# A change to a kernel

A Trainium2 kernel in raw Bass. Each change is traced through the code before it is run; then its result is given, and at the end why.

## The inputs

From the reference program:

~~~python
D_MODEL = 1024
BATCH = 1
SEQ = 256
DEPTH = 2
GRID_W = 64
CTX_LEN = 256
F_GROUPS = 4
F_GROUP_DIM = D_MODEL // 8
F_WIDTH = F_GROUPS * F_GROUP_DIM
HEAD_DIM = 64
N_HEADS = (D_MODEL // 2) // HEAD_DIM
N_KV_HEADS = N_HEADS // 4
GQ = N_HEADS // N_KV_HEADS
Q_WIDTH = N_HEADS * HEAD_DIM
KV_WIDTH = N_KV_HEADS * HEAD_DIM
KV_START = F_WIDTH + Q_WIDTH
MIX_IN = F_WIDTH + Q_WIDTH + 2 * KV_WIDTH
MIX_OUT = F_WIDTH + Q_WIDTH
Q_BLOCK = 128
ROPE_THETA = 10000.0
AXIS_ROT_DIM = HEAD_DIM // 2
ATTN_SCALE = HEAD_DIM ** -0.5
D_INNER = 2 * D_MODEL
SSM_HEAD_DIM = 64
N_SSM_HEADS = D_INNER // SSM_HEAD_DIM
N_GROUPS = 4
HEADS_PER_GROUP = N_SSM_HEADS // N_GROUPS
D_STATE = 128
D_CONV = 5
CONV_PAD = D_CONV // 2
CONV_DIM = D_INNER + 2 * N_GROUPS * D_STATE
SSM_IN = D_INNER + CONV_DIM + 2 * N_SSM_HEADS
CHUNK = 128
DT_MIN = 0.001
DT_MAX = 0.1
A_MIN = 1.0
A_MAX = 16.0
D_FF = 2816
N_EXPERTS = 8
TOP_K = 2
D_FF_EXPERT = 3584
N_EVEN = (DEPTH + 1) // 2
N_ODD = DEPTH // 2
~~~

The reference program's inputs, by name, type and shape:

~~~text
x: float32 [1, 256, 1024]
c: float32 [1, 1024]
ctx: float32 [1, 256, 1024]
c_ctx: float32 [1024]
ada_w: float32 [2, 1024, 6144]
ada_b: float32 [2, 6144]
norm_w: float32 [2, 4, 1024]
mix_in_w: float32 [1, 1024, 1280]
q_norm_w: float32 [1, 64]
k_norm_w: float32 [1, 64]
mix_out_w: float32 [1, 1024, 1024]
ffn_gu_w: float32 [1, 1024, 5632]
ffn_down_w: float32 [1, 2816, 1024]
ssm_in_w: float32 [1, 1024, 5184]
ssm_conv_w: float32 [1, 5, 3072]
ssm_conv_b: float32 [1, 3072]
ssm_dt_bias: float32 [1, 2, 32]
ssm_a_log: float32 [1, 2, 32]
ssm_d: float32 [1, 32]
ssm_norm_w: float32 [1, 2048]
ssm_out_w: float32 [1, 2048, 1024]
router_w: float32 [1, 1024, 8]
moe_gu_w: float32 [1, 8, 1024, 7168]
moe_down_w: float32 [1, 8, 3584, 1024]
~~~

## The kernel

This version passes the check below. Parts that the changes do not touch are left out, as marked.

~~~python
from contextlib import ExitStack
import numpy as np
import concourse.bass as bass
from concourse import mybir
P = 128
D_MODEL = 1024
SEQ = 256
CTX_LEN = 256
GRID_W = 64
F_GROUPS = 4
F_GROUP_DIM = D_MODEL // 8
F_WIDTH = F_GROUPS * F_GROUP_DIM
# ... lines 13 to 20 left out
N_GROUPS = 4
# ... lines 22 to 30 left out
KC = D_MODEL // P
LAT, CTX = (0, 1), (2, 3)
NBLK = 4
# ... lines 34 to 36 left out
SPL = 4
UCOL = 256
# ... lines 39 to 42 left out
U_MIXOUT = D_MODEL // UCOL
FFN_STEPS = D_FF // UCOL
FFN_CHUNKS = 2 * FFN_STEPS
FFN_SLOTS = 2
MCOL = 512
MOE_STEPS = D_FF_EXPERT // MCOL
MOE_UNITS = 6 * MOE_STEPS
MOE_PIECES = 2 * MOE_UNITS
GROUP_UNITS = 5
# ... lines 52 to 55 left out
S_GRP = S_DT + 1
S_SSMOUT = S_GRP + N_GROUPS * GROUP_UNITS
S_MOE = S_SSMOUT + 2 * U_MIXOUT
CAP = 128
C_ID, C_ONE, C_TF, C_TB, C_ST, C_IO, C_I8, C_SEL = 0, 128, 256, 384, 512, 640, 768, 776
N_CONST = 784
V_ADAB, V_CONVB, V_NORM, V_SNORM, V_C, V_CC, V_CONVW = 0, 96, 120, 184, 200, 208, 216
# ... lines 63 to 69 left out
AX = mybir.AxisListType
# ... lines 71 to 104 left out
    first = np.concatenate([pos, ch, rope], axis=1).astype(np.float32)
    return c, first
N_FIRST = 4 * SEQ + 2 * P + 128
def build(nc, A, out):
    es = ExitStack()
    with es:
        def sb(name, shape, dt=F32):
            return es.enter_context(nc.sbuf_tensor(name, shape, dt))
        def sem(name):
            return es.enter_context(nc.semaphore(name))
        bank = [es.enter_context(nc.psum_tensor(f"bank{i}", [P, 512], F32)) for i in range(8)]
# ... lines 116 to 120 left out
        hth = sb("hth", [P, 2, 512], F32R)
        htl = sb("htl", [P, 2, 512], F32R)
        xres = sb("xres", [P, 2, D_MODEL])
        con = sb("con", [P, N_CONST])
        cols = sb("cols", [P, N_COLS])
        ada = sb("ada", [P, 2, 48, 2])
        moda = sb("moda", [P, 4, KC, 2])
        gatec = sb("gatec", [P, 4, KC, 2])
        sc = sb("sc", [P, KC, 32])
        ss = sb("ss", [P, 32])
        rms = sb("rms", [P, 32])
        rstd = sb("rstd", [P, 32])
        epsc = sb("epsc", [P, 1])
        AR = 18592
        ar = sb("ar", [P, AR])
        xh = xh_t[:, :].rearrange("p (k n) -> p k n", k=KC)
        xl = xl_t[:, :].rearrange("p (k n) -> p k n", k=KC)
        xh16 = xh_t[:, :].rearrange("p (k n) -> p k n", k=16)
        xl16 = xl_t[:, :].rearrange("p (k n) -> p k n", k=16)
        ident = con[:, C_ID:C_ID + P]
        ones = con[:, C_ONE:C_ONE + P]
        tri = [con[:, C_TF:C_TF + P], con[:, C_TB:C_TB + P]]
        strict = con[:, C_ST:C_ST + P]
        iota = con[:, C_IO:C_IO + P]
        iota8 = con[:, C_I8:C_I8 + 8]
# ... lines 146 to 149 left out
            def take(self, n):
                a = self.mem[:, self.at:self.at + n]
                self.at += n
                assert self.at <= self.size, self.at
                return a
        def v3(a, k):
            return a.rearrange("p (k n) -> p k n", k=k)
# ... lines 157 to 159 left out
        xn = [m0.take(D_MODEL) for _ in range(2)]
        t32 = m0.take(D_MODEL)
        t32b = ar[:, AR - D_MODEL:]
        px = v3(m0.take(NBLK * MIX_IN), NBLK)
        first = m0.take(N_FIRST)
# ... lines 165 to 228 left out
        ce = [s0.take(512) for _ in range(2)]
        hst = [[s0.take(512), s0.take(512)], [s0.take(512), sx.take(512)]]
        ssg2 = sx.take(256)
        aT, selr = hth[:, 1, 0:256], htl[:, 1, 0:64]
        o0 = Arena(0)
# ... lines 234 to 258 stand in the diff
        posm2 = v3(o0.take(16), 2)
        gd, ge, gs, g1, g2 = (o0.take(2) for _ in range(5))
        most_f = o0.take(1)
        first_cap, row_of, pick = (v3(o0.take(16), 2) for _ in range(3))
        w1, w2, r1, r2 = (o0.take(2) for _ in range(4))
# ... lines 264 to 266 left out
        cnt = sb("cnt", [P, 9], I32)
        raw_landed = [sem(f"raw_landed{i}") for i in range(RAW)]
        hi_ready, lo_ready, piece_used = sem("hi_ready"), sem("lo_ready"), sem("piece_used")
        m_hi, m_lo, m_used = sem("m_hi"), sem("m_lo"), sem("m_used")
        ada_used, ada_part, ada_col, ada_done = (sem(n) for n in ("ada_used", "ada_part", "ada_col", "ada_done"))
        ld_x, ld_ctx, ld_con, ld_first, ld_vec, ld_qkw, ld_ssm, ld_rw = (
# ... lines 273 to 276 left out
        n_ss, n_rms, n_rstd, xn_ready, xt_done, xmod_done, xsplit_hi, xsplit_done = (
            sem(n) for n in ("n_ss", "n_rms", "n_rstd", "xn_ready", "xt_done", "xmod_done", "xsplit_hi", "xsplit_done"))
        lin_evac = sem("lin_evac")
# ... lines 280 to 284 left out
        grow_t, grow_ready = sem("grow_t"), sem("grow_ready")
        po_ss, po_rms, po_rstd, po_t, po_done = (sem(n) for n in ("po_ss", "po_rms", "po_rstd", "po_t", "po_done"))
        sil_done, h_done, ht_t, ht_hi, ht_lo, y_evac = (
# ... lines 288 to 290 left out
        dt_rows, dt_cols = sem("dt_rows"), sem("dt_cols")
        dt_v, dt_e, dt_a, dt_t, dt_x = (sem(n) for n in ("dt_v", "dt_e", "dt_a", "dt_t", "dt_x"))
        pr_first = sem("pr_first")
        pr_copy, cv_v, cv_acc, cv_out, tr_t, tr_copy, cb_t, cb_m = (
            sem(n) for n in ("pr_copy", "cv_v", "cv_acc", "cv_out", "tr_t", "tr_copy", "cb_t", "cb_m"))
        zs_done = sem("zs_done")
        xe_ready, st_t, st_v, st_done = (sem(n) for n in ("xe_ready", "st_t", "st_v", "st_done"))
        xdt_ready, bc_t, ce_exp, sg_ready, mt_exp, mt_ready, ce_ready, yy_t = (
            sem(n) for n in ("xdt_ready", "bc_t", "ce_exp", "sg_ready", "mt_exp", "mt_ready", "ce_ready", "yy_t"))
        gy_v, gy_done, gq_done, gn_t, gn_copy, gn_rms, gn_rstd, gf_v, gf_hi, gf_done = (
            sem(n) for n in ("gy_v", "gy_done", "gq_done", "gn_t", "gn_copy", "gn_rms", "gn_rstd", "gf_v", "gf_hi", "gf_done"))
# ... lines 302 to 308 stand in the diff
        ssg = [st1, st2, ssg2, sc[:, :, :].rearrange("p k n -> p (k n)")]
        def unit_of_split(s):
            return 2 * ADA_FIRST + s if s < S_MIXOUT else s + 2 * N_ADA + U_MIXIN % 2
        def unit_of_ada(a):
            return 2 * a if a < ADA_FIRST else 2 * a + U_MIXIN + U_MIXIN % 2
        U_MOE = unit_of_split(S_MOE)
        def wcols(w, c0, n):
            return w.rearrange("(t p) n -> p t n", p=P)[:, :, c0:c0 + n]
# ... lines 317 to 323 left out
        def raw_ada(a):
            s = slot(unit_of_ada(a))
            return raw[:, s:s + 2, :].rearrange("p s n -> p (s n)").rearrange("p (t n) -> p t n", t=KC)
        def rawv(u, t):
            return raw[:, slot(u), :].rearrange("p (t n) -> p t n", t=t)
        order_moe = moe_order(MOE_STEPS)
        def pos_of(order):
# ... lines 331 to 336 stand in the diff
        POSTS = ([(0, b // 2, b) for b in range(4)] + [(1, b // 2, b) for b in range(4)] +
                 [(2, 0, b) for b in range(2)] + [(3, 0, b) for b in range(2)])
        GROWS = [(0, 0), (0, 1), (1, 0), (1, 1), (2, 0), (3, 0)]
        def grow_tile(r):
            return grow[r] if r < 4 else mgrow[r - 4]
# ... lines 342 to 347 left out
        def post_src(n):
# ... lines 349 to 357 stand in the diff
        AT_SCALE = HEAD_DIM ** -0.5
# ... lines 359 to 394 left out
        LIN_MIXOUT = U_MIXIN * NBLK
        LIN_SSMOUT = LIN_MIXOUT + 2 * NBLK
# ... lines 397 to 409 left out
        P_MOE = 2 * S_MOE
# ... lines 411 to 414 left out
        C_MOE, Y_MOE = FFN_CHUNKS, 8
# ... lines 416 to 422 left out
        def _(sp):
# ... lines 424 to 439 left out
            def load(u, kind, n, dst, src):
                free(u)
                sp.dma_start(dst, src).then_inc(raw_landed[slot(u)], 16)
                owner[slot(u)] = (kind, n)
# ... lines 444 to 450 left out
            def load_cols(s, w, c0, n=UCOL):
                u = unit_of_split(s)
                load(u, "split", s, rawv(u, 8)[:, :, 0:n], wcols(w, c0, n))
# ... lines 454 to 464 left out
            for i in range(2 * U_MIXOUT):
                half, kh = divmod(i % U_MIXOUT, 2)
# ... lines 467 to 480 left out
            for n, (kind, g, i) in enumerate(ssd_order):
# ... lines 482 to 484 left out
                if kind == "bc":
                    u = unit_of_split(s)
                    load(u, "split", s, rawv(u, 8)[:, :, 0:P], wcols(w_in, b0 + g * P, P))
                    sp.dma_start(rawv(u, 8)[:, :, P:2 * P], wcols(w_in, c0 + g * P, P)).then_inc(raw_landed[slot(u)], 16)
                else:
                    load_cols(s, w_in, (x0 if kind == "x" else 0) + g * 512 + i * UCOL)
                if n == 2:
                    sp.wait_ge(xsplit_done, N_SSM + 4)
                    for dst, src in ((dbias, A["ssm_dt_bias"].rearrange("l d h -> (l d h)")),
                                     (arow, A["ssm_a_log"].rearrange("l d h -> (l d h)")),
# ... lines 495 to 506 stand in the diff
                gu = A["moe_gu_w"][0][bass.ds(e, 1)].rearrange("o k n -> (o k) n")
                dn = A["moe_down_w"][0][bass.ds(e, 1)].rearrange("o k n -> (o k) n")
                for i, (k, j, h) in enumerate(order_moe):
                    u = U_MOE + i
                    if keep and i == 2 * RAW:
                        sp.wait_ge(y_evac, Y_MOE + 2 * it)
                        sp.dma_start(moe_rows.rearrange("(e p) n -> e p n", p=P)[bass.ds(e - 1, 1)].rearrange("o p n -> (o p) n"),
                                     yexp).then_inc(rows_out, 16)
# ... lines 515 to 546 left out
        def _(pool):
# ... lines 548 to 625 left out
        def _(pe):
            mm = pe.matmul
            def tok3(o, a_hi, a_lo, w_hi, w_lo, first, last, group=True):
                kw = {} if group else {"skip_group_check": True}
                mm(o, a_hi, w_hi, start=first, stop=False, **kw)
                mm(o, a_hi, w_lo, start=False, stop=False, **kw)
                return mm(o, a_lo, w_hi, start=False, stop=last, **kw)
            def wpart(p, t, n, off=0, width=None):
                a = t * n + off
                return hi[:, p % SPL, a:a + (width or n)], lo[:, p % SPL, a:a + (width or n)]
# ... lines 636 to 658 left out
            def norm_t(n):
                pe.wait_ge(xn_ready, n + 1)
                if n >= 2:
                    pe.wait_ge(xmod_done, n - 1)
                for k in range(KC):
                    m = pe.transpose(norm_bank(n, k), xn_of(n)[:, k * P:(k + 1) * P], ident)
                m.then_inc(xt_done, 1)
# ... lines 666 to 950 left out
            def yy(g, q):
                d, hp, _ = unit_heads(g, q)
# ... lines 953 to 959 left out
                for last in (False, True):
                    for b in range(2):
                        x, y_ = (state_of(d, b), ce) if last else (xdt[b], mt)
                        for i in range(2):
                            a = (hp % 2) * SEQ + b * P
                            m = mm(bank[6 + hp // 2][i * 64:i * 64 + 64, a:a + P],
                                   x[:, (2 * hp + i) * 64:(2 * hp + i) * 64 + 64],
                                   y_[q % 2][:, (2 * i + b) * P:(2 * i + b + 1) * P],
# ... lines 968 to 985 stand in the diff
                        proj("z", g - 1, k // 2, k % 2)
                    if k == 6:
                        pe.wait_ge(pr_copy, 2 * N_GROUPS * GROUP_UNITS)
                    if k >= 6:
                        ssm_out((k - 6) // 2, (k - 6) % 2)
# ... lines 991 to 1026 left out
            for g in range(N_GROUPS):
                for k in range(SLOTS):
                    if g > 0:
# ... lines 1030 to 1063 stand in the diff
                ud, cd, td = it * MOE_PIECES, C_MOE + it * MOE_STEPS, it * MOE_STEPS
                for j in range(MOE_STEPS + 2):
                    for kind in ("g", "u") if j < MOE_STEPS else ():
                        o = bank[4 if kind == "g" else 5][:, :]
                        for h in range(2):
# ... lines 1069 to 1074 stand in the diff
                                    pe.wait_ge(m_lo, ud + p + t // 2 + 1)
                                m = tok3(o, xgh[:, k, :], xgl[:, k, :], *mpiece(p + t // 2, t % 2 * MCOL),
                                         first=(k == 0), last=(k == KC - 1))
# ... lines 1078 to 1087 left out
                    if j >= 2:
# ... lines 1089 to 1091 left out
                        for h in range(2):
                            p = 2 * pos_moe[("d", j - 2, h)]
                            for t in range(2):
                                pe.wait_ge(m_lo, ud + p + t + 1)
                                a = (2 * h + t) * P
                                for half in range(2):
                                    m = tok3(bank[half][:, :], hth[:, j % 2, a:a + P], htl[:, j % 2, a:a + P],
                                             *mpiece(p + t, half * 512),
                                             first=(j == 2 and h == 0 and t == 0),
                                             last=(j == MOE_STEPS + 1 and h == 1 and t == 1))
                                m.then_inc(m_used, 1)
            def gather(it):
# ... lines 1104 to 1112 stand in the diff
                    pe.wait_ge(y_evac, 2 * it + Y_MOE + 2)
                    pe.wait_ge(cmb_add, 4 * c + 1)
                for half in range(2):
                    if b == 1:
                        pe.wait_ge(cmb_add, 4 * c + 1 + half + 1)
# ... lines 1118 to 1124 stand in the diff
                        for b in range(2):
                            m = pe.transpose(bank[2][:, b * P:(b + 1) * P], slotg[:, b, :], ident)
                        m.then_inc(gs_t, 1)
# ... lines 1128 to 1139 left out
            with pe.If(most > CAP):
                with pe.Fori(0, N_EXPERTS) as e:
                    n = pe.value_load(cnt[0:1, bass.ds(e, 1)], min_val=0, max_val=2 * P)
                    with pe.If(n > CAP):
# ... lines 1144 to 1146 left out
                            combine(e + N_EXPERTS, e + 1, b)
                    with pe.Else():
# ... lines 1149 to 1155 stand in the diff
        def _(act):
            A_ = act.activation
            spl = [0]
            def hi_piece(p):
                u = unit_of_split(p // 2)
                if p % 2 == 0:
                    act.wait_ge(raw_landed[slot(u)], landed[u])
                if p >= SPL:
                    act.wait_ge(piece_used, p - SPL + 1)
                A_(hi[:, p % SPL, :], raw[:, slot(u), (p % 2) * PIECE:(p % 2 + 1) * PIECE], ACT.Copy
                   ).then_inc(hi_ready, 1)
            def hi_to(n):
                while spl[0] < min(n, P_MOE):
                    if not P_GRP <= spl[0] < P_SSMOUT:
                        hi_piece(spl[0])
                    spl[0] += 1
# ... lines 1172 to 1181 left out
            def own(ins):
                ins.then_inc(astep, 1)
                steps[0] += 1
                act.wait_ge(astep, steps[0])
# ... lines 1186 to 1194 left out
            def norm_a(n):
                if n < 4:
                    act.wait_ge(*((ld_x, 16) if n < 2 else (ld_ctx, 16)))
                else:
                    act.wait_ge(po_done, n - 3)
                if n >= 2:
                    act.wait_ge(xt_done, n - 1)
                if n == 0:
                    act.wait_ge(eps_ready, 1)
                A_(xn_of(n), xblk[NORMS[n][2]], ACT.Square, accum_out=ss[:, n:n + 1]).then_inc(n_ss, 1)
                act.wait_ge(n_ss, n + 1)
                A_(rms[:, n:n + 1], ss[:, n:n + 1], ACT.Sqrt, scale=1.0 / D_MODEL, bias=epsc[:, 0:1]).then_inc(n_rms, 1)
            def norm_b(n):
                m, s, b = NORMS[n]
                act.wait_ge(xt_done, n + 1)
                act.wait_ge(mod_ready, 1 if m == 0 else 8)
                if n >= 2:
                    act.wait_ge(xsplit_done, n - 1)
                a_, b_ = mod_cols(m, s)
                for k in range(KC):
                    i = A_(t32_of(n)[:, k * P:(k + 1) * P], norm_bank(n, k),
                           ACT.Identity, scale=a_[:, k:k + 1], bias=b_[:, k:k + 1])
                i.then_inc(xmod_done, 1)
            def post_a(n):
                A_(pjunk if n < 8 else mpjunk, post_src(n), ACT.Square, accum_out=ss[:, 14 + n:15 + n]).then_inc(po_ss, 1)
                act.wait_ge(po_ss, n + 1)
                A_(rms[:, 14 + n:15 + n], ss[:, 14 + n:15 + n], ACT.Sqrt, scale=1.0 / D_MODEL, bias=epsc[:, 0:1]
                   ).then_inc(po_rms, 1)
# ... lines 1223 to 1290 left out
            def grow_out(r):
                act.wait_ge(grow_t, r + 1)
                for k in range(2):
                    i = A_(grow_tile(r)[:, k * 512:(k + 1) * 512], grow_bank(r, k)[:, :], ACT.Copy)
                i.then_inc(grow_ready, 1)
# ... lines 1296 to 1498 left out
            for k in range(SLOTS):
                project(0, k)
                if k == 8:
                    act.wait_ge(dt_v, 4)
                    A_(aT, bank[3][:, 0:256], ACT.Copy).then_inc(dt_e, 1)
                    A_(cdec[:, :, :], v3(bank[7][:, 0:256], 4), ACT.Exp, scale=-1.0).then_inc(dt_e, 1)
                    A_(eE[:, :, :], v3(st1, 4), ACT.Exp, scale=-1.0).then_inc(dt_e, 1)
            for g in range(N_GROUPS):
                for k in range(SLOTS):
                    if g > 0:
# ... lines 1509 to 1551 stand in the diff
                        if p < MOE_PIECES or after:
                            hi_moe(p, it)
                ud, cd, td = it * MOE_PIECES, C_MOE + it * MOE_STEPS, it * MOE_STEPS
                for j in range(MOE_STEPS + 2):
# ... lines 1556 to 1563 left out
                    if 1 <= j <= MOE_STEPS:
# ... lines 1565 to 1567 left out
                        A_(hth[:, (j - 1) % 2, :], bank[6 + (j - 1) % 2][:, :], ACT.Copy).then_inc(ht_hi, 1)
                    if j == 3 and c is not None:
                        act.wait_ge(gs_t, c + 1)
                        A_(gT[:, :, :], v3(bank[2][:, 0:2 * P], 2), ACT.Copy).then_inc(gT_ready, 1)
# ... lines 1572 to 1576 left out
                act.wait_ge(m_used, (it + 1) * MOE_PIECES)
# ... lines 1578 to 1584 stand in the diff
                expert(e, None, True)
            expert(N_EXPERTS - 1, 0, False)
            most = act.value_load(cnt[0:1, 8:9], min_val=0, max_val=2 * P)
            with act.If(most > CAP):
                with act.Fori(0, N_EXPERTS) as e:
                    n = act.value_load(cnt[0:1, bass.ds(e, 1)], min_val=0, max_val=2 * P)
# ... lines 1591 to 1595 left out
                    with act.Else():
                        it = e + N_EXPERTS
# ... lines 1598 to 1604 stand in the diff
            post_a(10)
            post_a(11)
        @block.vector
        def _(dve):
            TT, TS, STT = dve.tensor_tensor, dve.tensor_scalar, dve.scalar_tensor_tensor
# ... lines 1610 to 1613 left out
            def lo_to(n):
                while spl[0] < min(n, P_MOE):
                    p = spl[0]
                    if P_GRP <= p < P_SSMOUT:
                        dve.wait_ge(g_hi, p - P_GRP + 1)
                    else:
                        dve.wait_ge(hi_ready, p + 1 - (N_GRP if p >= P_SSMOUT else 0))
                    lo_sub(p, slot(unit_of_split(p // 2)), p % 2, lo_ready)
                    spl[0] += 1
            def lo_moe(p, it):
                dve.wait_ge(m_hi, it * MOE_PIECES + p + 1)
                lo_sub(p, slot(U_MOE + p // 2), p % 2, m_lo)
            steps = [0]
            def own(ins):
                ins.then_inc(vstep, 1)
                steps[0] += 1
                dve.wait_ge(vstep, steps[0])
# ... lines 1631 to 1650 left out
            def norm_a(n):
                dve.wait_ge(n_rms, n + 1)
                dve.reciprocal(rstd[:, n:n + 1], rms[:, n:n + 1]).then_inc(n_rstd, 1)
                dve.wait_ge(n_rstd, n + 1)
                TS(xn_of(n), xblk[NORMS[n][2]], rstd[:, n:n + 1], None, ALU.mult).then_inc(xn_ready, 1)
            def norm_b(n):
                b = NORMS[n][2]
                dve.wait_ge(xmod_done, n + 1)
                dve.tensor_copy(xh[:, :, b * P:(b + 1) * P], v3(t32_of(n), KC)).then_inc(xsplit_hi, 1)
                dve.wait_ge(xsplit_hi, n + 1)
                TT(xl[:, :, b * P:(b + 1) * P], v3(t32_of(n), KC), xh[:, :, b * P:(b + 1) * P].bitcast(F32), ALU.subtract
                   ).then_inc(xsplit_done, 1)
            def post(n):
                m, s, b = POSTS[n]
                t = ptmp if n < 8 else mptmp
                dve.wait_ge(po_rms, n + 1)
                dve.reciprocal(rstd[:, 14 + n:15 + n], rms[:, 14 + n:15 + n]).then_inc(po_rstd, 1)
                dve.wait_ge(po_rstd, n + 1)
# ... lines 1669 to 1676 stand in the diff
            ada_take(1)
            norm_a(2)
            norm_a(3)
# ... lines 1680 to 1950 left out
            for k in range(SLOTS):
                project(0, k)
                if k == 7:
# ... lines 1954 to 1956 left out
                    TT(st1, bank[7][:, 0:256], p_, ALU.subtract).then_inc(dt_v, 1)
                if k == 8:
                    dve.wait_ge(dt_e, 3)
                    TT(aT[64:128, :], bank[3][64:128, 0:256], aT[64:128, :].bitcast(F32), ALU.subtract).then_inc(dt_x, 1)
# ... lines 1961 to 1964 left out
            for g in range(N_GROUPS):
# ... lines 1966 to 2031 stand in the diff
                    own(dve.tensor_reduce(r, pick[:, :, :], AX.X, ALU.add))
# ... lines 2033 to 2040 left out
            def add(it, b):
# ... lines 2042 to 2047 left out
            def expert(e, it, c, after):
# ... lines 2049 to 2053 left out
                for j in range(MOE_STEPS + 2):
# ... lines 2055 to 2062 left out
                    if 1 <= j <= MOE_STEPS:
                        dve.wait_ge(ht_hi, td + j)
                        TT(htl[:, (j - 1) % 2, :], bank[6 + (j - 1) % 2][:, :], hth[:, (j - 1) % 2, :].bitcast(F32),
                           ALU.subtract).then_inc(ht_lo, 1)
                    if j == 2 and c is None and isinstance(it, int):
                        rows_of_tokens()
# ... lines 2069 to 2077 stand in the diff
                    if j == MOE_STEPS and after:
                        dve.wait_ge(m_used, ud + 2 * pos_moe[("u", MOE_STEPS - 1, 1)] + 2)
# ... lines 2080 to 2083 left out
                dve.wait_ge(m_used, (it + 1) * MOE_PIECES)
                if after and not isinstance(it, int) or isinstance(c, int):
# ... lines 2086 to 2092 stand in the diff
            expert(N_EXPERTS - 1, N_EXPERTS - 1, 0, False)
            for b in range(2):
                add(0, b)
            most = dve.value_load(cnt[0:1, 8:9], min_val=0, max_val=2 * P)
            with dve.If(most > CAP):
                with dve.Fori(0, N_EXPERTS) as e:
                    n = dve.value_load(cnt[0:1, bass.ds(e, 1)], min_val=0, max_val=2 * P)
                    with dve.If(n > CAP):
# ... lines 2101 to 2105 left out
                        for b in range(2):
                            add(e + 1, b)
                    with dve.Else():
                        it = e + N_EXPERTS
# ... lines 2110 to 2116 stand in the diff
            with dve.Else():
                dve.wait_ge(cmb_add, 5)
                dve.sem_inc(cmb_add, 4 * N_EXPERTS)
            post(10)
            post(11)
# ... lines 2122 to 2124 left out
def kernel(**inputs):
# ... lines 2126 to 2130 left out
    const, first = shape_constants()
# ... lines 2132 to 2140 left out
~~~

## The check

Each version is built for the chip and then run in the instruction-level simulator with its race detector on. The run must end, and the outputs must be finite and agree with the reference within bounds. A version can fail by a data race, a semaphore race, a deadlock, NaN or inf, wrong values, a read of memory that it has not written, or a refusal by the build. The simulator fills memory that was never written with NaN and refuses most reads of bytes that still belong to an earlier tile.

## Change 1, to the kernel above

~~~diff
--- before.py
+++ after.py
@@ -234,25 +234,25 @@
         yout = v3(o0.take(2 * D_MODEL), 2)
         mgrow = [o0.take(D_MODEL) for _ in range(2)]
         mptmp = o0.take(D_MODEL)
-        mxn = [o0.take(D_MODEL) for _ in range(2)]
         mt32, mt32b = o0.take(D_MODEL), o0.take(D_MODEL)
-        mpjunk = mt32b
+        xT = [v3(t, KC) for t in (mt32, mt32b)]
+        mpjunk = o0.take(D_MODEL)
         yexp = o0.take(D_MODEL)
         msg = o0.take(MCOL)
         mhb = [o0.take(MCOL) for _ in range(2)]
         xgh, xgl = (v3(a[:, 0:KC * P], KC) for a in (xh_t, xl_t))
         slot1 = v3(o0.take(256), 2)
-        lgT = o0.take(256)
-        rwh, rwl = (v3(a[:, 0, 0:64], 8) for a in (hth, htl))
         rows2 = v3(o0.take(2 * D_MODEL), 2)
         slotg = v3(o0.take(256), 2)
         gT = v3(o0.take(256), 2)
         rw = v3(o0.take(64), 8)
+        rwa = v3(o0.take(64), 8)
+        lgc = o0.take(8)
         lg = v3(o0.take(16), 2)
         top = v3(o0.take(16), 2)
         idxf = v3(o0.take(16), 2)
-        sel1 = v3(o0.take(16), 2)
-        sel2 = v3(o0.take(16), 2)
+        sel12 = o0.take(32).rearrange("p (b c n) -> p b c n", b=2, c=2)
+        sel1, sel2 = sel12[:, :, 0, :], sel12[:, :, 1, :]
         comb = v3(o0.take(16), 2)
         mask = v3(o0.take(16), 2)
         posm = v3(o0.take(16), 2)
@@ -302,7 +302,9 @@
         lg_t, rt_v, rt_e, rt_t, rt_done = (sem(n) for n in ("lg_t", "rt_v", "rt_e", "rt_t", "rt_done"))
         slot_ready, gat_t, gat_mod, gat_hi, gat_lo, gs_ready, gs_t, gT_ready, cmb_t, cmb_add = (
             sem(n) for n in ("slot_ready", "gat_t", "gat_mod", "gat_hi", "gat_lo", "gs_ready", "gs_t", "gT_ready", "cmb_t", "cmb_add"))
-        rw_hi, rw_lo, lg_rows, lg_copy = (sem(n) for n in ("rw_hi", "rw_lo", "lg_rows", "lg_copy"))
+        rw_scaled, lg_const, rt_cnt = (sem(n) for n in ("rw_scaled", "lg_const", "rt_cnt"))
+        so_half, o_sq, o_ev, ph_t, x_half = (sem(n) for n in ("so_half", "o_sq", "o_ev", "ph_t", "x_half"))
+        rx_t, rx_act, rx_dve = (sem(n) for n in ("rx_t", "rx_act", "rx_dve"))
         stored = sem("stored")
         rows_out, row_ready, rows_in = sem("rows_out"), sem("row_ready"), sem("rows_in")
         vstep, astep = sem("vstep"), sem("astep")
@@ -331,6 +333,9 @@
             return {k: i for i, k in enumerate(order)}
         pos_moe = pos_of(order_moe)
         xblk = [xres[:, 0, :], xres[:, 1, :], xctx[:, 0, :], xctx[:, 1, :]]
+        SSM_OUT = ((0, 0), (1, 0), (0, 1), (1, 1), (2, 0), (2, 1), (3, 0), (3, 1))
+        def out_bank(b, half):
+            return bank[2 * half + b]
         NORMS = ([(0, b // 2, b) for b in range(4)] + [(1, b // 2, b) for b in range(4)] +
                  [(2, b // 2, b) for b in range(4)] + [(3, 0, b) for b in range(2)])
         N_MLP, N_SSM, N_MOE = 4, 8, 12
@@ -349,9 +354,9 @@
             b = POSTS[n][2]
             return y[:, b, :] if n < 8 else yout[:, b, :]
         def xn_of(n):
-            return mxn[n % 2] if n >= N_MOE else xn[n % 2]
+            return xn[n % 2]
         def t32_of(n):
-            return (mt32, mt32b)[n % 2] if n >= N_MOE else (t32, t32b)[n % 2]
+            return (t32, t32b)[n % 2]
         def mod_cols(m, s):
             l, w = m // 2, m % 2
             return moda[:, m, :, s], ada[:, l, 24 * w:24 * w + KC, s]
@@ -495,12 +500,14 @@
                                      (drow, A["ssm_d"][0])):
                         sp.dma_start(dst, src.partition_broadcast(P)).then_inc(ld_ssm, 16)
             for i in range(2 * U_MIXOUT):
-                kh, q = divmod(i, U_MIXOUT)
+                kq, half = SSM_OUT[i]
                 if i == RAW // 2:
                     sp.wait_ge(yy_t, N_GROUPS * NQ)
                 if i == RAW // 2 + 1:
                     sp.wait_ge(gn_t, N_GROUPS)
-                load_cols(S_SSMOUT + i, A["ssm_out_w"][0][kh * D_MODEL:(kh + 1) * D_MODEL, :], q * UCOL)
+                u = unit_of_split(S_SSMOUT + i)
+                load(u, "split", S_SSMOUT + i, rawv(u, 4),
+                     wcols(A["ssm_out_w"][0][kq * 4 * P:(kq + 1) * 4 * P, :], half * 512, 512))
             sp.wait_ge(gf_done, 4)
             sp.dma_start(rw, A["router_w"][0].rearrange("(t p) n -> p t n", p=P)).then_inc(ld_rw, 16)
             def expert_weights(e, it, first, keep=False):
@@ -968,18 +975,21 @@
                                    start=(d == 0 and hp % 2 == 0 and b == 0 and not last),
                                    stop=(d == 1 and hp % 2 == 1 and b == 1 and last), skip_group_check=True)
                 m.then_inc(yy_t, 1)
-            def ssm_out(i, h):
-                kh, q = divmod(i, U_MIXOUT)
+            def ssm_out(i, h, blocks=LAT):
+                kq, half = SSM_OUT[i]
                 p = 2 * (S_SSMOUT + i) + h
-                pe.wait_ge(gf_done, 2 * kh + h + 1)
+                pe.wait_ge(gf_done, kq + 1)
                 pe.wait_ge(lo_ready, p + 1)
-                for b in LAT:
-                    for t in range(4):
-                        k = 8 * kh + 4 * h + t
-                        m = tok3(bank[q][:, b * UCOL:(b + 1) * UCOL], xh16[:, k, b * P:(b + 1) * P],
-                                 xl16[:, k, b * P:(b + 1) * P], *wpart(p, t, UCOL),
-                                 first=(k == 0 and b == 0), last=(k == 15 and b == 1), group=False)
-                m.then_inc(piece_used, 1)
+                for b in blocks:
+                    for t in range(2):
+                        k = 4 * kq + 2 * h + t
+                        m = tok3(out_bank(b, half)[:, :], xh16[:, k, b * P:(b + 1) * P],
+                                 xl16[:, k, b * P:(b + 1) * P], *wpart(p, t, 512),
+                                 first=(k == 0), last=(k == 15))
+                if blocks[-1] == LAT[-1]:
+                    m.then_inc(piece_used, 1)
+                elif h == 1:
+                    m.then_inc(so_half, 1)
             def project(g, k):
                 if g == N_GROUPS:
                     if k < 4:
@@ -1030,34 +1040,51 @@
                         late(g - 1, k)
                     scan(g, k)
             pe.wait_ge(sg_ready, N_GROUPS * NQ)
-            for i in range(2, 2 * U_MIXOUT):
-                if i == 3:
+            for i in range(2, 6):
+                if i == 4:
                     late(N_GROUPS - 1, 2)
                 for h in range(2):
                     ssm_out(i, h)
-                if i == U_MIXOUT:
+                if i == 4:
                     pe.wait_ge(gy_v, 4 * N_GROUPS)
                     pe.wait_ge(gn_copy, N_GROUPS)
                     for r in (4, 5):
                         grow_(r)
-            norm_t(12)
-            norm_t(13)
-            pe.wait_ge(xsplit_done, 14)
-            pe.wait_ge(rw_lo, 1)
+            for b in LAT:
+                for i in (6, 7):
+                    for h in range(2):
+                        ssm_out(i, h, (b,))
+            def rows_t(b, half):
+                pe.wait_ge(*((po_done, 9 + b) if half else (x_half, b + 1)))
+                pe.wait_ge(grow_ready, 5 + b)
+                for k in range(4 * half, 4 * half + 4):
+                    m = pe.transpose(bank[4 + 2 * b + half][:, (k % 4) * P:(k % 4 + 1) * P],
+                                     xres[:, b, k * P:(k + 1) * P], ident)
+                m.then_inc(rx_t, 1)
+            def logits(b):
+                for k in range(KC):
+                    if k % 4 == 0:
+                        pe.wait_ge(*((rx_dve, 1) if b == 1 and k == 4 else (rx_act, 2 * b + k // 4 + 1)))
+                    m = mm((bank[0], bank[4])[b][:, 0:8], xT[b][:, k, :], rwa[:, k, :], start=(k == 0), stop=(k == KC - 1))
+                m.then_inc(lg_t, 1)
+            rows_t(0, 0)
+            rows_t(0, 1)
+            pe.wait_ge(ld_rw, 16)
             for k in range(KC):
-                m = tok3(bank[4][0:8, 0:2 * P], rwh[:, k, :], rwl[:, k, :], xh[:, k, 0:2 * P], xl[:, k, 0:2 * P],
-                         first=(k == 0), last=(k == KC - 1))
-            m.then_inc(lg_rows, 1)
-            pe.wait_ge(lg_copy, 1)
-            for b in range(2):
-                m = pe.transpose(bank[5][:, 32 + 8 * b:40 + 8 * b], lgT[0:8, b * P:(b + 1) * P], ident[0:8, 0:8])
-            m.then_inc(lg_t, 1)
+                m = mm(bank[1][:, 0:8], ada[:, 1, 24 + k, 0:1].to_broadcast((P, P)), rw[:, k, :],
+                       start=(k == 0), stop=(k == KC - 1))
+            m.then_inc(lg_const, 1)
+            rows_t(1, 0)
+            pe.wait_ge(rw_scaled, 1)
+            logits(0)
+            rows_t(1, 1)
+            logits(1)
             pe.wait_ge(rt_v, 1)
-            mm(bank[5][:, 0:8], strict, mask[:, 0, :], start=True, stop=True)
-            mm(bank[5][:, 8:16], strict, mask[:, 1, :], start=True, stop=False)
-            mm(bank[5][:, 8:16], ones, mask[:, 0, :], start=False, stop=True)
-            mm(bank[5][:, 16:24], ones, mask[:, 0, :], start=True, stop=False)
-            mm(bank[5][:, 16:24], ones, mask[:, 1, :], start=False, stop=True).then_inc(rt_t, 1)
+            mm(bank[1][:, 0:8], strict, mask[:, 0, :], start=True, stop=True)
+            mm(bank[1][:, 8:16], strict, mask[:, 1, :], start=True, stop=False)
+            mm(bank[1][:, 8:16], ones, mask[:, 0, :], start=False, stop=True).then_inc(rt_t, 1)
+            mm(bank[5][:, 0:8], ones, mask[:, 0, :], start=True, stop=False)
+            mm(bank[5][:, 0:8], ones, mask[:, 1, :], start=False, stop=True).then_inc(rt_cnt, 1)
             def mpiece(p, a):
                 return hi[:, p % SPL, a:a + 512], lo[:, p % SPL, a:a + 512]
             def moe_swiglu(it, at_step):
@@ -1069,6 +1096,8 @@
                             p = 2 * pos_moe[(kind, j, h)]
                             if h == 0:
                                 pe.wait_ge(sil_done if kind == "g" else h_done, cd + j)
+                            if j == 0 and kind == "g" and h == 1:
+                                pe.wait_ge(gat_lo, 2 * it + 2)
                             for t in range(4):
                                 k = 4 * h + t
                                 if t % 2 == 0:
@@ -1104,9 +1133,10 @@
                 pe.wait_ge(slot_ready, it + 1)
                 for k in range(KC):
                     for b in range(2):
-                        m = mm(bank[2 + k // 4][:, (k % 4) * P:(k % 4 + 1) * P], mxn[b][:, k * P:(k + 1) * P],
+                        m = mm(bank[2 + k // 4][:, (k % 4) * P:(k % 4 + 1) * P], xres[:, b, k * P:(k + 1) * P],
                                slot1[:, b, :], start=(b == 0), stop=(b == 1))
-                m.then_inc(gat_t, 1)
+                    if k % 4 == 3:
+                        m.then_inc(gat_t, 1)
             def combine(it, c, b):
                 if b == 0:
                     pe.wait_ge(gT_ready, c + 1)
@@ -1118,7 +1148,7 @@
                     mm(bank[2 + half][:, :], gT[:, b, :], yexp[:, half * 512:(half + 1) * 512],
                        start=True, stop=True).then_inc(cmb_t, 1)
             def expert(it, c, after):
-                pe.wait_ge(gat_lo, it + 1)
+                pe.wait_ge(gat_lo, 2 * it + 1)
                 def at_step(j):
                     if j == 3 and c is not None:
                         pe.wait_ge(gs_ready, c + 1)
@@ -1149,7 +1179,7 @@
                         it = e + N_EXPERTS
                         for s, before, per in ((m_used, it * MOE_PIECES, MOE_PIECES),
                                                (ht_t, it * MOE_STEPS, MOE_STEPS),
-                                               (gat_t, it, 1), (gs_t, e + 1, 1), (cmb_t, 4 * (e + 1), 4)):
+                                               (gat_t, 2 * it, 2), (gs_t, e + 1, 1), (cmb_t, 4 * (e + 1), 4)):
                             pe.wait_ge(s, before)
                             pe.sem_inc(s, per)
         @block.scalar
@@ -1509,43 +1539,63 @@
                         late(g - 1, k)
                     scan(g, k)
             late(N_GROUPS - 1, 1)
-            hi_to(2 * S_SSMOUT + 4 + SPL)
+            hi_to(2 * S_SSMOUT + 7 + SPL)
             late(N_GROUPS - 1, 3)
             norm_rms(3, 4)
-            hi_to(2 * S_SSMOUT + 6 + SPL)
+            hi_to(2 * S_SSMOUT + 9 + SPL)
             norm_hi(3)
-            hi_to(2 * S_SSMOUT + 8 + SPL)
-            for q in range(U_MIXOUT):
-                p = 2 * (S_SSMOUT + U_MIXOUT + q)
-                hi_to(p + 1 + SPL)
-                hi_to(p + 2 + SPL)
-                act.wait_ge(piece_used, p + 2)
-                A_(yout[:, :, q * UCOL:(q + 1) * UCOL], v3(bank[q][:, :], 2), ACT.Copy).then_inc(lin_evac, 1)
-                if q == 0:
-                    for r in (4, 5):
-                        grow_out(r)
-            act.wait_ge(lin_evac, LIN_SSMOUT + U_MIXOUT)
-            post_a(8)
-            post_a(9)
-            norm_a(12)
-            norm_a(13)
+            hi_to(2 * S_SSMOUT + 10 + SPL)
+            act.wait_ge(gf_done, 4)
+            for r in (4, 5):
+                grow_out(r)
+            hi_to(P_MOE)
+            def out_square(b, half):
+                if b == 0:
+                    act.wait_ge(so_half, half + 1)
+                else:
+                    act.wait_ge(piece_used, P_MOE - 2 * (1 - half))
+                c = 26 + 2 * b + half
+                A_((mpjunk, yexp)[b][:, half * 512:(half + 1) * 512], out_bank(b, half)[:, :], ACT.Square,
+                   accum_out=ss[:, c:c + 1]).then_inc(o_sq, 1)
+            def out_rms(n):
+                act.wait_ge(po_ss, n + 1)
+                A_(rms[:, 14 + n:15 + n], ss[:, 14 + n:15 + n], ACT.Sqrt, scale=1.0 / D_MODEL, bias=epsc[:, 0:1]
+                   ).then_inc(po_rms, 1)
+            def row_rms(b):
+                n = N_MOE + b
+                act.wait_ge(po_done, n - 3)
+                A_((mpjunk, yexp)[b], xres[:, b, :], ACT.Square, accum_out=ss[:, n:n + 1]).then_inc(n_ss, 1)
+                act.wait_ge(n_ss, n + 1)
+                A_(rms[:, n:n + 1], ss[:, n:n + 1], ACT.Sqrt, scale=1.0 / D_MODEL, bias=epsc[:, 0:1]).then_inc(n_rms, 1)
+            def rows_copy(b, half):
+                act.wait_ge(rx_t, 2 * b + half + 1)
+                A_(xT[b][:, 4 * half:4 * half + 4, :], v3(bank[4 + 2 * b + half][:, :], 4), ACT.Copy).then_inc(rx_act, 1)
+            out_square(0, 0)
+            out_square(0, 1)
+            out_rms(8)
             hi_moe(0, 0, True)
+            out_square(1, 0)
+            out_square(1, 1)
+            out_rms(9)
+            row_rms(0)
+            rows_copy(0, 0)
+            rows_copy(0, 1)
             hi_moe(1, 0, True)
-            norm_b(12)
-            norm_b(13)
+            rows_copy(1, 0)
+            row_rms(1)
             hi_moe(2, 0, True)
             hi_moe(3, 0, True)
-            act.wait_ge(lg_rows, 1)
-            A_(lgT[0:8, :], bank[4][0:8, 0:2 * P], ACT.Copy).then_inc(lg_copy, 1)
             act.wait_ge(rt_v, 2)
             A_(ge, gd, ACT.Exp).then_inc(rt_e, 1)
             def gather_mod(it):
-                act.wait_ge(gat_t, it + 1)
                 a_, b_ = mod_cols(3, 0)
                 for k in range(KC):
+                    if k % 4 == 0:
+                        act.wait_ge(gat_t, 2 * it + k // 4 + 1)
                     i = A_(mt32[:, k * P:(k + 1) * P], bank[2 + k // 4][:, (k % 4) * P:(k % 4 + 1) * P],
                            ACT.Identity, scale=a_[:, k:k + 1], bias=b_[:, k:k + 1])
-                i.then_inc(gat_mod, 1)
+                    if k % 4 == 3:
+                        i.then_inc(gat_mod, 1)
             def expert(it, c, after):
                 def look(key):
                     for p in range(2 * pos_moe[key] + SPL, 2 * pos_moe[key] + SPL + 2):
@@ -1578,7 +1628,6 @@
                 if after and not isinstance(it, int) or isinstance(c, int):
                     act.wait_ge(rows_out, 16 * it)
                 A_(yexp[:, 0:512], bank[0][:, :], ACT.Copy).then_inc(y_evac, 1)
-            act.wait_ge(xsplit_done, 14)
             gather_mod(0)
             expert(0, None, True)
             with act.Fori(1, N_EXPERTS - 1) as e:
@@ -1598,7 +1647,7 @@
                         for s, before, per in ((m_hi, it * MOE_PIECES, MOE_PIECES),
                                                (sil_done, C_MOE + it * MOE_STEPS, MOE_STEPS),
                                                (ht_hi, it * MOE_STEPS, MOE_STEPS),
-                                               (gat_mod, it, 1), (gT_ready, e + 1, 1), (y_evac, Y_MOE + 2 * it, 1)):
+                                               (gat_mod, 2 * it, 2), (gT_ready, e + 1, 1), (y_evac, Y_MOE + 2 * it, 1)):
                             act.wait_ge(s, before)
                             act.sem_inc(s, per)
             act.wait_ge(cmb_add, 4 * (N_EXPERTS + 1) + 1)
@@ -1669,8 +1718,25 @@
                 dve.wait_ge(grow_ready, grow_of(n) + 1)
                 STT(t, post_src(n), rstd[:, 14 + n:15 + n], grow_tile(grow_of(n)), ALU.mult, ALU.mult
                     ).then_inc(po_t, 1)
-                dve.wait_ge(po_t, n + 1)
+                dve.wait_ge(po_t, n + 1 if n < 8 else n - 1)
                 TT(xblk[b], xblk[b], t, ALU.add).then_inc(po_done, 1)
+            def post_out(b):
+                n = 8 + b
+                for half in range(2):
+                    dve.wait_ge(o_sq, 2 * b + half + 1)
+                    dve.tensor_copy(yout[:, b, half * 512:(half + 1) * 512], out_bank(b, half)[:, :]).then_inc(o_ev, 1)
+                c = 26 + 2 * b
+                TT(ss[:, 14 + n:15 + n], ss[:, c:c + 1], ss[:, c + 1:c + 2], ALU.add).then_inc(po_ss, 1)
+                dve.wait_ge(po_rms, n + 1)
+                dve.reciprocal(rstd[:, 14 + n:15 + n], rms[:, 14 + n:15 + n]).then_inc(po_rstd, 1)
+                dve.wait_ge(po_rstd, n + 1)
+                dve.wait_ge(o_ev, 2 * b + 2)
+                dve.wait_ge(grow_ready, 5)
+                for half in range(2):
+                    o = slice(half * 512, (half + 1) * 512)
+                    STT(mptmp[:, o], yout[:, b, o], rstd[:, 14 + n:15 + n], mgrow[0][:, o], ALU.mult, ALU.mult).then_inc(ph_t, 1)
+                    dve.wait_ge(ph_t, 2 * b + half + 1)
+                    TT(xres[:, b, o], xres[:, b, o], mptmp[:, o], ALU.add).then_inc(po_done if half else x_half, 1)
             ada_take(0)
             norm_a(0)
             norm_a(1)
@@ -1966,66 +2032,55 @@
                 for k in range(SLOTS):
                     scan(g, k)
             gated(N_GROUPS - 1)
-            lo_to(2 * S_SSMOUT + 4 + SPL)
+            lo_to(2 * S_SSMOUT + 7 + SPL)
             norm_ab(3)
-            lo_to(2 * S_SSMOUT + 6 + SPL)
+            lo_to(2 * S_SSMOUT + 9 + SPL)
             norm_lo(3)
-            for i in range(6, 16):
-                lo_to(2 * S_SSMOUT + i + 1 + SPL)
+            lo_to(P_MOE)
             dve.wait_ge(ld_rw, 16)
-            dve.tensor_copy(rwh, rw).then_inc(rw_hi, 1)
-            dve.wait_ge(rw_hi, 1)
-            TT(rwl, rw, rwh.bitcast(F32), ALU.subtract).then_inc(rw_lo, 1)
-            post(8)
-            post(9)
-            norm_a(12)
-            norm_a(13)
+            TT(rwa[:, :, :], rw[:, :, :], moda[:, 3, :, 0:1].to_broadcast((P, KC, 8)), ALU.mult).then_inc(rw_scaled, 1)
+            post_out(0)
             lo_moe(0, 0)
-            lo_moe(1, 0)
-            norm_b(12)
-            norm_b(13)
-            lo_moe(2, 0)
-            lo_moe(3, 0)
-            dve.wait_ge(lg_t, 1)
-            own(dve.tensor_copy(lg[:, :, :], v3(bank[5][:, 32:48], 2)))
+            post_out(1)
+            dve.wait_ge(lg_const, 1)
+            own(dve.tensor_copy(lgc, bank[1][:, 0:8]))
+            dve.wait_ge(rx_t, 4)
+            dve.tensor_copy(xT[1][:, 4:8, :], v3(bank[7][:, :], 4)).then_inc(rx_dve, 1)
             for b in range(2):
+                n = N_MOE + b
+                dve.wait_ge(n_rms, n + 1)
+                own(dve.reciprocal(rstd[:, n:n + 1], rms[:, n:n + 1]))
+                dve.wait_ge(lg_t, b + 1)
+                own(STT(lg[:, b, :], (bank[0], bank[4])[b][:, 0:8], rstd[:, n:n + 1], lgc, ALU.mult, ALU.add))
                 own(dve.max(top[:, b, :], lg[:, b, :]))
                 own(dve.max_index(idx8[:, b, :], top[:, b, :], lg[:, b, :]))
             own(dve.tensor_copy(idxf[:, :, :], idx8[:, :, :]))
-            for b in range(2):
-                TS(sel1[:, b, :], iota8, idxf[:, b, 0:1], None, ALU.is_equal)
-                own(TS(sel2[:, b, :], iota8, idxf[:, b, 1:2], None, ALU.is_equal))
-            TT(mask[:, :, :], sel1[:, :, :], sel2[:, :, :], ALU.add).then_inc(rt_v, 1)
+            own(TT(sel12, iota8.unsqueeze(1).unsqueeze(1).to_broadcast((P, 2, 2, 8)),
+                   idxf[:, :, 0:2].unsqueeze(3).to_broadcast((P, 2, 2, 8)), ALU.is_equal))
+            TT(mask[:, :, :], sel1, sel2, ALU.add).then_inc(rt_v, 1)
             TT(gd, top[:, :, 1], top[:, :, 0], ALU.subtract).then_inc(rt_v, 1)
-            dve.wait_ge(rt_e, 1)
-            own(TS(gs, ge, 1.0, None, ALU.add))
-            own(dve.reciprocal(g1, gs))
-            own(TT(g2, ge, g1, ALU.mult))
-            for b in range(2):
-                own(TS(comb[:, b, :], sel1[:, b, :], g1[:, b:b + 1], None, ALU.mult))
-                own(STT(comb[:, b, :], sel2[:, b, :], g2[:, b:b + 1], comb[:, b, :], ALU.mult, ALU.add))
+            dve.wait_ge(rt_v, 1)
+            own(TS(posm[:, :, :], mask[:, :, :], -1000.0, 1000.0, ALU.mult, ALU.add))
             dve.wait_ge(rt_t, 1)
-            own(STT(posm[:, :, :], mask[:, :, :], -1000.0, v3(bank[5][:, 0:16], 2), ALU.mult, ALU.add))
-            own(TS(posm[:, :, :], posm[:, :, :], 1000.0, None, ALU.add))
-            own(TS(posm2[:, :, :], posm[:, :, :], -float(CAP), None, ALU.add))
-            own(dve.tensor_reduce(most_f, bank[5][:, 16:24], AX.X, ALU.max))
-            dve.tensor_copy(cnt[:, 8:9], most_f)
-            dve.tensor_copy(cnt[:, 0:8], bank[5][:, 16:24]).then_inc(rt_done, 1)
+            own(TT(posm[:, :, :], v3(bank[1][:, 0:16], 2), posm[:, :, :], ALU.add))
             def slots(e, it, pm):
                 for b in range(2):
-                    i = TS(slot1[:, b, :], iota, pm[:, b, bass.ds(e, 1)], None, ALU.is_equal)
+                    i = TS(slot1[:, b, :], iota, pm[:, b, bass.ds(e, 1)], rstd[:, N_MOE + b:N_MOE + b + 1],
+                           ALU.is_equal, ALU.mult)
                 i.then_inc(slot_ready, 1)
             def gather_split(it):
-                dve.wait_ge(gat_mod, it + 1)
-                dve.tensor_copy(xgh, v3(mt32, KC)).then_inc(gat_hi, 1)
-                dve.wait_ge(gat_hi, it + 1)
-                TT(xgl, v3(mt32, KC), xgh.bitcast(F32), ALU.subtract).then_inc(gat_lo, 1)
+                for half in range(2):
+                    x, k = v3(mt32, KC), slice(4 * half, 4 * half + 4)
+                    dve.wait_ge(gat_mod, 2 * it + half + 1)
+                    dve.tensor_copy(xgh[:, k, :], x[:, k, :]).then_inc(gat_hi, 1)
+                    dve.wait_ge(gat_hi, 2 * it + half + 1)
+                    TT(xgl[:, k, :], x[:, k, :], xgh[:, k, :].bitcast(F32), ALU.subtract).then_inc(gat_lo, 1)
             def rows_of_tokens():
                 own(TS(first_cap[:, :, :], posm[:, :, :], float(CAP), None, ALU.is_lt))
                 own(TS(first_cap[:, :, N_EXPERTS - 1:], first_cap[:, :, N_EXPERTS - 1:], 0.0, None, ALU.mult))
                 own(STT(row_of[:, :, :], iota8.unsqueeze(1).to_broadcast((P, 2, 8)), float(P), posm[:, :, :], ALU.mult, ALU.add))
                 for choice, g, w, r in ((sel1, g1, w1, r1), (sel2, g2, w2, r2)):
-                    own(TT(pick[:, :, :], choice[:, :, :], first_cap[:, :, :], ALU.mult))
+                    own(TT(pick[:, :, :], choice, first_cap[:, :, :], ALU.mult))
                     own(dve.tensor_reduce(w, pick[:, :, :], AX.X, ALU.add))
                     own(TT(w, w, g, ALU.mult))
                     own(TT(pick[:, :, :], pick[:, :, :], row_of[:, :, :], ALU.mult))
@@ -2069,9 +2124,10 @@
                     if j in (5, 6) and isinstance(c, int):
                         rows_sum(j - 5)
                     if j == 1 and c is not None:
-                        dve.wait_ge(slot_ready, it + 1)
+                        pm = posm if isinstance(it, int) else posm2
                         for b in range(2):
-                            i = TS(slotg[:, b, :], slot1[:, b, :], comb[:, b, bass.ds(e, 1)], None, ALU.mult)
+                            i = TS(slotg[:, b, :], iota, pm[:, b, bass.ds(e, 1)], comb[:, b, bass.ds(e, 1)],
+                                   ALU.is_equal, ALU.mult)
                         i.then_inc(gs_ready, 1)
                     if j == J_SLOTS and after:
                         slots(e + 1, it + 1, posm)
@@ -2086,7 +2142,22 @@
                     dve.wait_ge(rows_out, 16 * it)
                 dve.tensor_copy(yexp[:, 512:1024], bank[1][:, :]).then_inc(y_evac, 1)
             slots(0, 0, posm)
+            lo_moe(1, 0)
+            own(TS(posm2[:, :, :], posm[:, :, :], -float(CAP), None, ALU.add))
+            dve.wait_ge(rt_cnt, 1)
+            own(dve.tensor_reduce(most_f, bank[5][:, 0:8], AX.X, ALU.max))
+            dve.tensor_copy(cnt[:, 8:9], most_f)
+            dve.tensor_copy(cnt[:, 0:8], bank[5][:, 0:8]).then_inc(rt_done, 1)
+            lo_moe(2, 0)
             gather_split(0)
+            lo_moe(3, 0)
+            dve.wait_ge(rt_e, 1)
+            own(TS(gs, ge, 1.0, None, ALU.add))
+            own(dve.reciprocal(g1, gs))
+            own(TT(g2, ge, g1, ALU.mult))
+            for b in range(2):
+                own(TS(comb[:, b, :], sel1[:, b, :], g1[:, b:b + 1], None, ALU.mult))
+                own(STT(comb[:, b, :], sel2[:, b, :], g2[:, b:b + 1], comb[:, b, :], ALU.mult, ALU.add))
             expert(0, 0, None, True)
             with dve.Fori(1, N_EXPERTS - 1) as e:
                 expert(e, e, None, True)
@@ -2110,7 +2181,7 @@
                         for s, before, per in ((m_lo, it * MOE_PIECES, MOE_PIECES),
                                                (h_done, C_MOE + it * MOE_STEPS, MOE_STEPS),
                                                (ht_lo, it * MOE_STEPS, MOE_STEPS),
-                                               (slot_ready, it, 1), (gs_ready, e + 1, 1), (gat_hi, it, 1), (gat_lo, it, 1),
+                                               (slot_ready, it, 1), (gs_ready, e + 1, 1), (gat_hi, 2 * it, 2), (gat_lo, 2 * it, 2),
                                                (y_evac, Y_MOE + 2 * it, 1), (cmb_add, 4 * (e + 1) + 1, 4)):
                             dve.wait_ge(s, before)
                             dve.sem_inc(s, per)
~~~

### Trace

1. The diff, hunk by hunk.
- Arena `o0`: `mxn` and `lgT` go, and with them `rwh` and `rwl`, the views of `hth` and `htl`. `xT` views `mt32`/`mt32b`; `mpjunk` gets its own 1024 columns; `rwa`, `lgc`, `sel12` are added.
- Semaphores: `rw_hi`, `rw_lo`, `lg_rows`, `lg_copy` are replaced by `rw_scaled`, `lg_const`, `rt_cnt`, `so_half`, `o_sq`, `o_ev`, `ph_t`, `x_half`, `rx_*`.
- `SSM_OUT`, and `out_bank(b, half)` = `bank[2*half+b]`; `xn_of`/`t32_of` lose the MoE branch.
- SP: output weights come as 4 k-tiles of 512 columns.
- PE: `ssm_out`, then `rows_t`, logits, constant, counts; gather reads `xres`, `gat_t` counts 2 per `it`.
- ACT: `out_square`, `out_rms`, `row_rms`, `rows_copy`; `gather_mod` in halves.
- DVE: `post_out`, logits and routing in rows, `rstd` folded into `slot1`, `slotg` straight from `iota`, split in halves, late `comb` and `cnt`.
- The three skip lists change gather counts to 2 per `it`.

2. Weight layout. `rawv(u, 4)` splits a 2048-column unit into 4 tiles of 512. A piece is 1024 columns, so `wpart(p, t, 512)` with t = 0, 1 reads offsets 0 and 512. For i=0 (kq 0, half 0), k runs 0,1 then 2,3; for i=6 (kq 3) k runs 12..15. Each bank starts at k=0 and stops at k=15: half 0 visits i=0,1,4,6 and half 1 visits i=2,3,5,7, each kq once. This closes.

3. Does piece recycling deadlock? `hi_to(2*S_SSMOUT + 7 + SPL)` goes to relative piece 10, which needs relative piece 6 used: i=3, h=0, kq 1, `gf_done` 2, before PE's `late(N_GROUPS - 1, 2)`. `9 + SPL` reaches piece 12 and needs piece 8 used (i=4, kq 2, `gf_done` 3). `10 + SPL` needs piece 9, same unit. The last pieces 14 and 15 need 10 and 11, i=5. Units 6 and 7 occupy exactly the 4 slots while both blocks run over them; `piece_used` rises only for b=1. If SP holds a unit for `gn_t`, PE still reaches `late` with pieces already made. No cycle appears in the printed lines.

4. `so_half`: for b=0 the h=1 matmul of i=6 gives 1 and of i=7 gives 2, matching `out_square(0, half)`. For b=1, half 0 waits `P_MOE - 2`, after i=6; half 1 waits `P_MOE`. The matmuls finish in program order, by the Trainium skill's TensorE page, so banks 0, 2, 1, 3 are complete when read. DVE reads each only after `o_sq` 1..4, so ACT and DVE do not meet on a bank there.

5. Which banks does the new PE tail write, and who still needs them? By `out_bank`: (b0,h0)=0, (b1,h0)=1, (b0,h1)=2, (b1,h1)=3. `rows_t(0, 0)` writes bank 4 after `x_half` 1 and `grow_ready` 5; `rows_t(0, 1)` writes bank 5 after `po_done` 9. `rows_t(1, *)` write 6 and 7 after `grow_ready` 6. Their sources `xres` are updated by the STT/TT pair before `x_half` and `po_done`. These are ordered.

6. Next on PE comes `pe.wait_ge(ld_rw, 16)` and `mm(bank[1][:, 0:8], ada[:, 1, 24 + k, 0:1]...)`. Bank 1 holds block 1's output, columns 0..511. What says that bank is evacuated? Its readers are ACT `out_square(1, 0)` (giving `o_sq` 3) and DVE `tensor_copy(yout[:, 1, 0:512], out_bank(1, 0))` in `post_out(1)` (giving `o_ev` 3).

7. PE's waits up to that matmul: `x_half` 1, `grow_ready` 5, `po_done` 9, `ld_rw` 16. `po_done` 9 is the last increment of `post_out(0)`: eight earlier posts plus n=8. DVE then runs `lo_moe(0, 0)` and only afterwards `post_out(1)`. So `po_done` 9 precedes the copy of bank 1 instead of following it. `x_half` 1 is earlier still. `ld_rw` comes from SP, which waits only for `gf_done` 4 and its loads. `grow_ready` 5 comes from ACT before any `out_square`.

8. Could ACT's read be ordered another way? `post_out(0)` needs `po_rms` 9, from `out_rms(8)`, and ACT runs that before `hi_moe(0, 0, True)` and `out_square(1, 0)`. So the chain behind `po_done` 9 does not include the bank 1 square either. The first wait that would imply it is `rows_t(1, 0)` with `x_half` 2, and that stands after the constant's matmuls.

9. Consequence: PE's start=True matmul overwrites columns 0..7 of bank 1 with nothing ordering it against the ACT read and the DVE read of the same bytes. The Trainium skill's PSUM page also states that two engines in one bank and quadrant at once raise a collision. If PE goes first, `yout[:, 1, 0:8]` takes the constant logits, so values would be wrong too; the unordered pair is the earlier finding.

10. Remaining bank use, briefly. `logits(0)` writes bank 0, read by ACT and DVE for b=0 before `po_done` 9. `logits(1)` writes bank 4 columns 0..7 after `rx_act` 3; `rows_copy(0, 0)` gave `rx_act` 1. Bank 1's later reuse for `strict` follows `rt_v` 1, after DVE's `own` copy into `lgc`. Bank 5's counts follow `rows_copy(0, 1)`. These close.

11. Routing algebra: rstd·Σ(x·a·w) + Σ(b·w) equals the modulated logits. posm becomes count + 1000 − 1000·mask, as before. Gather uses raw rows with `rstd` in `slot1`. `gather_mod` overwrites `mt32`, which is `xT[0]`; `gat_t` follows `logits(0)` through `slot_ready` and `rt_v`. `gat_lo` 2·it+1 guards k 0..3 and 2·it+2 precedes h=1. The 2-per-`it` skip counts match.

12. Forecast: nothing in the printed lines orders the constant's matmuls into bank 1 against block 1's evacuation, on every schedule. The race detector should report it before the outputs are compared; wrong values are the runner-up.

Verdict before the run: it fails with a data race (chance of passing: 6 in 100).

### Result

The version failed with a data race.

~~~text
PsumBankConflict: PSUM bank conflict (core 0): PE WRITE(bank1) and the earlier Activation READ(bank1) both use PSUM bank 1, partitions 0-31, and nothing orders them: the earlier instruction is Activation instruction #808 and engine PE is only synchronized with Activation instructions through #806.
Prior Instruction I-12521 : ACT Activation wait:S[piece_used]>=170 out=[dt.float32@ar_set+8192:[[18592, 128], [1, 512]], dt.float32@ss_set+28:[[32, 128], [1, 1]]] in=[dt.float32@bank1_set:[[512, 128], [1, 512]], 0, 1, 0] func=ActivationFunctionType.Square  update:S[o_sq]++1
Current Instruction I-7566 :  PE Matmult wait:S[ld_rw]>=16 out=[dt.float32@bank1_set:[[512, 128], [1, 8]]] in=[dt.float32@ar_set+13568:[[18592, 128], [1, 8]], dt.float32@ada_set+144:[[192, 128], [0, 128]]] start_tensor_calc=True stop_tensor_calc=False tile_size=(128, 128) tile_position=(0, 0) 
~~~

## Trying a fix

Steps 6 to 9 found this fault. The prior Activation instruction #808, waiting `piece_used` >= 170, is `out_square(1, 0)` reading bank 1; the current PE instruction, waiting `ld_rw` >= 16, is the constant's matmul. PE knows Activation only through #806. `rows_t(1, 0)` must precede it.

~~~diff
--- before.py
+++ after.py
@@ -1070,4 +1070,5 @@
             rows_t(0, 0)
             rows_t(0, 1)
+            rows_t(1, 0)
             pe.wait_ge(ld_rw, 16)
             for k in range(KC):
@@ -1075,5 +1076,4 @@
                        start=(k == 0), stop=(k == KC - 1))
             m.then_inc(lg_const, 1)
-            rows_t(1, 0)
             pe.wait_ge(rw_scaled, 1)
             logits(0)
~~~

`rows_t(1, 0)` waits for `x_half` 2. DVE raises it after both copies of block 1 (`o_ev` 4) and after `po_rms` 10, hence after `o_sq` 3 and 4. `post_out(1)` needs neither `lg_const` nor the transposes, so no cycle appears, and `rx_t` still counts (1, 0) third. The risk is a second fault in the routing tail or in left-out waits, which this stop hid. Chance of passing: 73 in 100.

The patched version passed the check.

The run confirms that the race on bank 1 is gone and that no second fault follows in the simulator; the patched version was not run on a chip. The patch cures the fault by reordering PE's work. "`rows_t(1, 0)` must precede it" is too strong: waits for `o_sq` 3 and `o_ev` 3 would do. It also holds the constant's matmuls until `x_half` 2, which is later than the release of bank 1 requires; they may still overlap the second half of `post_out(1)`'s final loop.

## Why change 1 failed

The deciding rule, from the Trainium skill's PSUM page and matched by the message: two engines on one bank and quadrant must be ordered.

The kernel before change 1 wrote its logits to banks 4 and 5, away from the output's banks, and only after `xsplit_done` 14.

A run on a chip could go wrong: a collision raises an error and corrupts reads, and an early matmul overwrites columns 0 to 7 of output not yet evacuated (not run).

The trace in hindsight. The forecast was right, and by the real cause. Step 6 asked what evacuates bank 1; steps 7 and 8 decided it by showing that `po_done` 9 does not cover either reader.

Step 5 closed on `grow_ready` for banks whose `grow_bank` line is left out; step 3's ordering also leans on partly left-out code. The patched version supports both under the simulator. Step 9's wrong values are a consequence of the same race and were not seen in a run; the patched version rules them out by the same order.

To carry over. When a change gives a PSUM bank a new use, list every reader of its old contents and check that the waits before the new write come after those readers. A wait on another block's progress covers them only if the awaited increment is ordered after their reads; `po_done` 9 here is not.
